# A change to a kernel

A Trainium2 kernel in Tile. Each change is traced through the code before it is run; then its result is given, and at the end why.

## The inputs

From the reference program:

~~~python
D_MODEL = 1024
BATCH = 1
SEQ = 128
DEPTH = 1
DEC_BATCH = 1
DEC_SEQ = 512
PAST_LEN = 128
GRID_W = 64
N_HEADS = 8
HEAD_K = 128
HEAD_V = 128
QK_DIM = N_HEADS * HEAD_K
V_DIM = N_HEADS * HEAD_V
QKV_DIM = 2 * QK_DIM + V_DIM
CHUNK = 64
SHORT_CONV = 5
CONV_DIM = 512
CONV_WIDTH = 31
FF_DIM = ((8 * D_MODEL // 3 + 255) // 256) * 256
IN_DIM = QKV_DIM + V_DIM + 4 * N_HEADS + 2 * CONV_DIM + 2 * D_MODEL
SPLITS = (QKV_DIM, QKV_DIM + V_DIM, QKV_DIM + V_DIM + 4 * N_HEADS,
          QKV_DIM + V_DIM + 4 * N_HEADS + 2 * CONV_DIM)
EPS = 1e-6
kernel_name = "hybrid_deltanet_conformer_diffusion_step"
_first_inputs = setup_inputs
_narrow_inputs = setup_inputs
~~~

The reference program's inputs, by name, type and shape:

~~~text
x_prompt: float32 [1, 128, 1024]
x_sample: float32 [1, 512, 1024]
state_delta: float32 [1, 1, 2, 8, 128, 128]
c: float32 [1, 1024]
c_ctx: float32 [1024]
w_ada: float32 [1, 1024, 6144]
b_ada: float32 [1, 6144]
norm1: float32 [1, 1024]
w_in: float32 [1, 1024, 7200]
conv_qkv: float32 [1, 5, 3072]
a_log: float32 [1, 2, 8]
dt_bias: float32 [1, 2, 8]
norm_o: float32 [1, 128]
w_a_out: float32 [1, 1024, 1024]
conv_dw: float32 [1, 31, 512]
b_dw: float32 [1, 512]
ln_g: float32 [1, 512]
ln_b: float32 [1, 512]
w_b_out: float32 [1, 512, 1024]
w_o: float32 [1, 1024, 1024]
norm2: float32 [1, 1024]
w_gu: float32 [1, 1024, 5632]
w_down: float32 [1, 2816, 1024]
norm_f: float32 [1024]
~~~

## The kernel

This version passes the check below. Parts that the changes do not touch are left out, as marked.

~~~python
import math
from contextlib import ExitStack
from itertools import chain
import concourse.bass as bass
from concourse import mybir
from concourse.masks import make_identity
from concourse._compat import with_exitstack
F32 = mybir.dt.float32
F32R = mybir.dt.float32r
F16 = mybir.dt.float16
I32 = mybir.dt.int32
AF = mybir.ActivationFunctionType
ALU = mybir.AluOpType
PSUM = bass.MemoryType.PSUM
DRAM = bass.MemoryType.DRAM
P = 128
D = 1024
NK = D // P
H = 8
NCH = 5
COLS = 644
HALF = 322
OFF = [0, 130, 258, 386, 514]
SPANS = [(0, 128), (130, 512)]
FF = 2816
NF = FF // P
CW = 31
EPS = 1e-6
NEG = -1.0e30
C_Z, C_AB, C_GLU, C_GATE = 3072, 4096, 4128, 5152
GRP = ((0, 4), (4, 1))
CONV_RATE = 5
PRI_A, PRI_B = 800, 400
def chain_late(make):
    yield from make()
@with_exitstack
def hybrid_step(ctx, tc, I, O, dbg=None):
    nc = tc.nc
    es = ctx.enter_context
    V, S_, G, PE = nc.vector, nc.scalar, nc.gpsimd, nc.tensor
    sb = es(tc.tile_pool(name="sb", bufs=1))
    dr = es(tc.tile_pool(name="dr", bufs=1, space=DRAM))
    ps = es(tc.tile_pool(name="ps", bufs=4, space=PSUM))
    BUFS = {"wr": 2, "wl": 2, "wh": 2, "sub": 3, "H": 4, "K": 4, "Q": 3, "C": 4, "F": 2, "dd": 3, "v2": 3, "S": 1, "y32": 1}
    SIZE = {"wr": 1024, "wl": 1024, "wh": 1024, "sub": 1024, "H": 4 * COLS, "K": 4 * COLS,
            "Q": 4 * COLS, "C": 2 + COLS, "F": COLS, "dd": 256, "v2": 512, "S": 512, "y32": 512}
    def T_(tag, name, dt=F32, cols=None):
        return sb.tile([P, cols or SIZE[tag]], dt, tag=tag, name=name, bufs=BUFS[tag])
    def const(name, shape, dt=F32):
        return sb.tile(list(shape), dt, name=name, bufs=1)
    def mm_ps():
        return ps.tile([P, 512], F32, tag="mm", name="mm")
    def sm_ps(dt=F32):
        return ps.tile([P, 512], dt, tag="sm", name="sm")
    def g3(ap, a):
        return ap.rearrange("p (a b) -> p a b", a=a)
    def bc(ap, shape):
        return ap.to_broadcast(shape)
    def dump(name, ap):
        if dbg is not None and name in dbg:
            nc.sync.dma_start(out=dbg[name], in_=ap.bitcast(F32) if ap.dtype == F32R else ap)
    def split(hi, lo, x, lo_eng=None):
        S_.activation(hi, x, AF.Copy)
        (lo_eng or V).tensor_tensor(out=lo, in0=x, in1=hi.bitcast(F32), op=ALU.subtract)
    def order(ins, before):
        tc.add_manual_dep(ins.ins, before.ins.name,
                          mybir.DependencyInfo(mybir.DependencyClass.NoSync, mybir.DependencyReason.DATA),
                          reason="order")
    def load_w(src, lo_eng=None, after=None):
        a, b = src.shape[1], src.shape[2]
        n = a * b
        wr = T_("wr", "wr")
        ld = nc.sync.dma_start(out=g3(wr[:, :n], a), in_=src)
        if after is not None:
            order(ld, after)
        wh = T_("wh", "wh", F32R)
        wl = T_("wl", "wl", F32R)
        split(wh[:, :n], wl[:, :n], wr[:, :n], lo_eng or G)
        return g3(wh[:, :n], a), g3(wl[:, :n], a)
    def cols_of(w, c0, n=P):
        return w[:, c0:c0 + n].rearrange("(k p) c -> p k c", p=P)
    def proj(w, xh, xl, nk):
        pp = (mm_ps(), mm_ps())
        wh, wl = w
        for kt in range(nk):
            for j, (a, b) in enumerate(((wh, xh), (wh, xl), (wl, xh))):
                for hf in range(2):
                    PE.matmul(pp[hf][:, :HALF], a[:, kt, :],
                              b[kt // 4][:, kt % 4, hf * HALF:(hf + 1) * HALF],
                              start=(kt == 0 and j == 0), stop=(kt == nk - 1 and j == 2))
        return pp
    def halves(pp, ap):
        for hf in range(2):
            yield pp[hf][:, :HALF], ap[:, hf * HALF:(hf + 1) * HALF]
    def rms_scale(out, ss, n):
        V.tensor_scalar(out=out, in0=ss, scalar1=1.0 / n, scalar2=EPS, op0=ALU.mult, op1=ALU.add)
        G.tensor_tensor(out=out, in0=out, in1=bc(mhalf, list(out.shape)), op=ALU.pow)
    x_rows = [I["x_prompt"][0]] + [I["x_sample"][0, 128 * i:128 * i + 128] for i in range(4)]
    w_in, w_ada = I["w_in"][0], I["w_ada"][0]
    wao, wbo, wo, wgu, wd = (I[k][0] for k in ("w_a_out", "w_b_out", "w_o", "w_gu", "w_down"))
    def load_x(n):
        t = T_("Q", f"x{n}")
        x3 = g3(t[:, :2560], NCH)
        c = slice(512 * n, 512 * n + 512)
        nc.sync.dma_start(out=x3[:, 0, :], in_=I["x_prompt"][0][:, c])
        nc.sync.dma_start(out=x3[:, 1:, :], in_=I["x_sample"][0][:, c].rearrange("(i p) c -> p i c", p=P))
        return x3
    rows = T_("dd", "rows")[:, :P]
    G.memset(rows, 0.0)
    for k, (nm, n) in enumerate((("c_ctx", 8), ("c", 8), ("norm1", 8), ("norm2", 8))):
        src = I[nm] if nm == "c_ctx" else I[nm][0]
        nc.sync.dma_start(out=rows[8 * k:8 * k + 8, :], in_=src.rearrange("(a b) -> a b", b=P))
    xs = [load_x(0), load_x(1)]
    ident = const("ident", [P, P])
    make_identity(nc, ident)
    ident16 = const("ident16", [P, P], F16)
    V.tensor_copy(ident16, ident)
    mhalf = const("mhalf", [P, 1])
    G.memset(mhalf, -0.5)
    maskadd = const("maskadd", [P, 2, P])
    off16 = const("off16", [P, 2, P], F16)
    vA = const("colA", [P, 5, 24])
    vB = const("colB", [P, P])
    vC = const("colC", [P, 48])
    modA = const("modA", [P, NK, 2])
    modB = const("modB", [P, NK, 2])
    mod2A = const("mod2A", [P, NK, 2])
    mod2B = const("mod2B", [P, NK, 2])
    sc = const("sc", [P, NK, 32])
    gdr = dr.tile([2, 2, D], F32, name="gdr")
    gcd = dr.tile([2, H, NCH, P], F32, name="gcd")
    ogd = dr.tile([H, P, COLS], F32, name="ogd")
    zd = dr.tile([H, P, COLS], F32, name="zd")
    tgd = dr.tile([2 * NK, P, COLS], F32, name="tgd")
    ucd = dr.tile([4, P, COLS], F32, name="ucd")
    atd = dr.tile([2, 2, NCH, P, 2, P], F32, name="atd")
    pc = sm_ps()
    PE.transpose(pc[:, :P], rows, ident)
    V.tensor_copy(vC[:, :32], pc[:, :32])
    th = const("th", [P, 16])
    S_.activation(th, vC[:, 0:16], AF.Tanh, scale=0.5)
    V.scalar_tensor_tensor(out=th, in0=th, scalar=1.0, in1=vC[:, 0:16], op0=ALU.add, op1=ALU.mult)
    G.memset(sc, 0.0)
    for r in range(2):
        V.tensor_scalar(out=sc[:, :, r], in0=th[:, 8 * r:8 * r + 8], scalar1=0.5, scalar2=None, op0=ALU.mult)
    ss = const("ss", [P, NCH, 2])
    s1 = const("s1", [P, NCH])
    hh = [g3(T_("H", f"hh{q}", F32R), 4) for q in range(2)]
    hl = [g3(T_("H", f"hl{q}", F32R), 4) for q in range(2)]
    xT = [g3(T_("K", f"xT{q}"), 4) for q in range(2)]
    for q in range(2):
        G.memset(xT[q][:, :, 128:130], 0.0)
        G.memset(xT[q][:, :, 642:644], 0.0)
    for n in range(2):
        for i in range(NCH):
            junk = T_("C", "junk")
            S_.activation(junk[:, :512], xs[n][:, i, :], AF.Square, accum_out=ss[:, i, n:n + 1])
    V.tensor_tensor(out=s1, in0=ss[:, :, 0], in1=ss[:, :, 1], op=ALU.add)
    rms_scale(s1, s1, D)
    for n in range(2):
        for i in range(NCH):
            V.tensor_scalar(out=xs[n][:, i, :], in0=xs[n][:, i, :], scalar1=s1[:, i:i + 1], scalar2=None,
                            op0=ALU.mult)
            pt = sm_ps()
            for k in range(4):
                PE.transpose(pt[:, 128 * k:128 * k + 128], xs[n][:, i, 128 * k:128 * k + 128], ident)
            dst = xT[n][:, :, OFF[i]:OFF[i] + P]
            if i % 2 == 0:
                S_.activation(dst, g3(pt, 4), AF.Copy)
            else:
                V.tensor_copy(dst, g3(pt, 4))
    for pr in range(4):
        ws = []
        for j in range(2):
            w = T_("K" if j == 0 else "Q", f"wada{pr}{j}")[:, :2048].rearrange("p (k c) -> p k c", k=NK)
            nc.sync.dma_start(out=w, in_=cols_of(w_ada, 1024 * j + 256 * pr, 256))
            ws.append(w)
        br = T_("dd", "br")[:, :P]
        for g in range(4):
            j, k = g // 2, g % 2
            c0 = 1024 * j + 256 * pr + 128 * k
            nc.sync.dma_start(out=br[32 * g:32 * g + 32, :], in_=I["b_ada"][0, c0:c0 + P].partition_broadcast(32))
        pa = sm_ps()
        for kk in range(NK):
# ... lines 185 to 188 left out
        V.tensor_tensor(out=br, in0=pa[:, :P], in1=br, op=ALU.add)
        pt = sm_ps()
        PE.transpose(pt[:, :P], br, ident)
        for k in range(2):
# ... lines 193 to 196 left out
            xk = xT[kt // 4][:, kt % 4, :]
            for r, (c0, n) in enumerate(SPANS):
                v = xk[:, c0:c0 + n]
                V.tensor_scalar(out=v, in0=v, scalar1=modA[:, kt, r:r + 1], scalar2=modB[:, kt, r:r + 1],
                                op0=ALU.mult, op1=ALU.add)
# ... lines 202 to 210 left out
    split(wabh, wabl, wabr.rearrange("p a b -> p (a b)"))
    pp = proj((g3(wabh, NK), g3(wabl, NK)), hh, hl, NK)
    abT = T_("F", "abT")
    for s, d in halves(pp, abT):
        S_.activation(d, s, AF.Copy)
    rows2 = T_("dd", "rows2")
    G.memset(rows2[96:128, :P], 0.0)
# ... lines 218 to 230 left out
    V.tensor_scalar(out=vB[:, 0:124], in0=pv[:, 128:252], scalar1=0.5, scalar2=None, op0=ALU.mult)
    V.tensor_copy(vB[:, 124:128], pv[:, 252:256])
    V.tensor_scalar(out=vC[:, 32:41], in0=pv[:, 256:265], scalar1=0.5, scalar2=None, op0=ALU.mult)
    NY = NCH * 32
    tx = T_("F", "tx")
    dtb = const("dtb", [P, 16])
    nc.sync.dma_start(out=dtb, in_=I["dt_bias"][0].rearrange("a b -> (a b)").partition_broadcast(P))
    ex = tx[:, :NY + 16]
    nc.sync.dma_start(out=ex[:, NY:], in_=I["a_log"][0].rearrange("a b -> (a b)").partition_broadcast(P))
    y = tx[:, 256:256 + NY].rearrange("p (a b c) -> p a b c", a=NCH, b=2)
    yf = tx[:, 256:256 + NY]
    def exact_exp(out, x, tmp):
        n = x.shape[1]
        k, r, u = (tmp[:, j * n:(j + 1) * n] for j in range(3))
        ki = tmp[:, 3 * n:4 * n].bitcast(I32)
        V.tensor_scalar(out=r, in0=x, scalar1=-87.0, scalar2=87.0, op0=ALU.max, op1=ALU.min)
        V.tensor_scalar(out=k, in0=r, scalar1=1.4426950408889634, scalar2=12582912.0, op0=ALU.mult, op1=ALU.add)
        V.tensor_scalar(out=k, in0=k, scalar1=12582912.0, scalar2=None, op0=ALU.subtract)
        V.scalar_tensor_tensor(out=r, in0=k, scalar=-0.693359375, in1=r, op0=ALU.mult, op1=ALU.add)
        V.scalar_tensor_tensor(out=r, in0=k, scalar=2.12194440e-4, in1=r, op0=ALU.mult, op1=ALU.add)
        V.tensor_scalar(out=ki, in0=k, scalar1=127.0, scalar2=8388608.0, op0=ALU.add, op1=ALU.mult)
        V.tensor_scalar(out=u, in0=r, scalar1=1.0 / math.factorial(7), scalar2=None, op0=ALU.mult)
        for j in range(6, 0, -1):
            V.scalar_tensor_tensor(out=u, in0=u, scalar=1.0 / math.factorial(j), in1=r, op0=ALU.add, op1=ALU.mult)
        V.scalar_tensor_tensor(out=out, in0=u, scalar=1.0, in1=ki.bitcast(F32), op0=ALU.add, op1=ALU.mult)
    for c0, cn in GRP:
        pt = g3(sm_ps(), 4)
        for c in range(cn):
            PE.transpose(pt[:, c, :], abT[:, OFF[c0 + c]:OFF[c0 + c] + P], ident)
        V.tensor_tensor(out=y[:, c0:c0 + cn, 0, :], in0=pt[:, :cn, 0:16], in1=bc(dtb.unsqueeze(1), [P, cn, 16]),
                        op=ALU.add)
        V.tensor_scalar(out=y[:, c0:c0 + cn, 1, :], in0=pt[:, :cn, 32:48], scalar1=-1.0, scalar2=None, op0=ALU.mult)
    V.scalar_tensor_tensor(out=ex[:, :NY], in0=yf, scalar=-1.0, in1=yf, op0=ALU.mult, op1=ALU.min)
    etmp = T_("sub", "etmp")
# ... lines 265 to 267 left out
    V.tensor_scalar(out=u, in0=e, scalar1=2.0, scalar2=None, op0=ALU.add)
    V.reciprocal(out=u, in_=u)
    V.tensor_tensor(out=s, in0=e, in1=u, op=ALU.mult)
    V.tensor_tensor(out=s2, in0=s, in1=s, op=ALU.mult)
    NT = 8
    V.tensor_scalar(out=u, in0=s2, scalar1=1.0 / (2 * NT + 1), scalar2=None, op0=ALU.mult)
    for k in range(NT - 1, 0, -1):
        V.scalar_tensor_tensor(out=u, in0=u, scalar=1.0 / (2 * k + 1), in1=s2, op0=ALU.add, op1=ALU.mult)
    V.scalar_tensor_tensor(out=u, in0=u, scalar=1.0, in1=s, op0=ALU.add, op1=ALU.mult)
    V.tensor_scalar(out=yf, in0=yf, scalar1=0.0, scalar2=None, op0=ALU.max)
    V.scalar_tensor_tensor(out=yf, in0=u, scalar=2.0, in1=yf, op0=ALU.mult, op1=ALU.add)
    gl_ = T_("dd", "gl")
    NG = 2 * H * NCH
    def v4(ap):
        return ap.rearrange("p (d h c) -> p d h c", d=2, h=H)
    g, lb = gl_[:, 0:NG], gl_[:, NG:2 * NG]
    for d in range(2):
        V.scalar_tensor_tensor(out=v4(g)[:, d].rearrange("p h c -> p c h"), in0=y[:, :, 0, 8 * d:8 * d + 8],
                               scalar=-1.0, in1=bc(ex[:, NY + 8 * d:NY + 8 * d + 8].unsqueeze(1), [P, NCH, H]),
                               op0=ALU.mult, op1=ALU.mult)
        V.tensor_scalar(out=v4(lb)[:, d].rearrange("p h c -> p c h"), in0=y[:, :, 1, 8 * d:8 * d + 8],
# ... lines 289 to 293 left out
    for d in range(2):
        sg = 1 if d == 0 else -1
        a, b = (0, -1) if d == 0 else (0, -1)
        G.affine_select(out=tri[:, 0, d, :], in_=tri[:, 0, d, :], pattern=[[sg, P]], compare_op=ALU.is_ge,
                        fill=0.0, base=0, channel_multiplier=-sg)
        G.affine_select(out=tri[:, 1, d, :], in_=tri[:, 1, d, :], pattern=[[-sg, P]], compare_op=ALU.is_gt,
                        fill=0.0, base=0, channel_multiplier=sg)
        G.affine_select(out=tri[:, 2, d, :], in_=tri[:, 2, d, :], pattern=[[0, P]], compare_op=ALU.is_ge,
                        fill=0.0, base=(63 if d == 0 else -64), channel_multiplier=-sg)
        G.affine_select(out=maskadd[:, d, :], in_=maskadd[:, d, :], pattern=[[sg, P]], compare_op=ALU.is_ge,
                        fill=NEG, base=0, channel_multiplier=-sg)
        o4 = off16[:, d, :].rearrange("p (b r) -> p b r", b=4)
        G.affine_select(out=o4, in_=o4, pattern=[[32 * sg, 4], [0, 32]], compare_op=ALU.is_gt, fill=0.0,
                        base=(0 if d == 0 else -31), channel_multiplier=-sg)
    V.tensor_tensor(out=tri[:, 2], in0=tri[:, 0], in1=tri[:, 2], op=ALU.subtract)
    dec = const("dec", [P, 3, NG])
    bcol, neg_eg = const("bcol", [P, NG]), const("neg_eg", [P, NG])
    gc = const("gc", [P, NG])
    pg = sm_ps()
    for d in range(2):
# ... lines 314 to 320 left out
    V.tensor_tensor(out=bcol, in0=lb, in1=gc, op=ALU.subtract)
    V.tensor_copy(dec[:, 0, :], pg[:, 0:80])
    V.tensor_tensor(out=dec[:, 1, :], in0=pg[:, 80:160], in1=lb, op=ALU.add)
# ... lines 324 to 328 left out
    V.tensor_scalar(out=neg_eg, in0=dec[:, 0, :], scalar1=-1.0, scalar2=None, op0=ALU.mult)
    neg_eg, bcol = v4(neg_eg), v4(bcol)
    pt = sm_ps()
# ... lines 332 to 335 left out
    dump("gc", gc)
    L16 = [const(f"L16{i}", [P, 4, P], F16) for i in range(9)]
    XA = [const(f"XA{i}", [P, 4, P], F16) for i in range(5)]
    XB = [const(f"XB{i}", [P, 4, P], F16) for i in range(5)]
    for t in XB:
        G.memset(t, 0.0)
    def proj_in(col, after=None):
        return proj(load_w(cols_of(w_in, col), after=after), hh, hl, NK)
    def conv_silu(pp, ct, out):
        ci = T_("C", "ci")
        G.memset(ci[:, 0:2], 0.0)
        for s, d in halves(pp, ci[:, 2:]):
            S_.activation(d, s, AF.Copy)
        acc = T_("C", "acc")
        n = 642
        for s, d in halves(pp, acc):
            S_.activation(d, s, AF.Copy, scale=vA[:, 2, ct:ct + 1])
        for k in (0, 1, 3, 4):
            V.scalar_tensor_tensor(out=acc[:, :n], in0=ci[:, k:k + n], scalar=vA[:, k, ct:ct + 1],
                                   in1=acc[:, :n], op0=ALU.mult, op1=ALU.add)
        S_.activation(ci[:, :n], acc[:, :n], AF.Tanh, scale=0.5)
        out = acc if out is None else out
        V.scalar_tensor_tensor(out=out[:, :n], in0=ci[:, :n], scalar=1.0, in1=acc[:, :n], op0=ALU.add, op1=ALU.mult)
        return out
    def t_chunks(src, fn):
        for c0, cn in GRP:
            pt = g3(sm_ps(), 4)
            for c in range(cn):
                PE.transpose(pt[:, c, :], src(c0 + c), ident)
            fn(c0, cn, pt[:, :cn, :])
    sj = const("sj", [P, P], F16)
    class Head:
        pass
    def head_qkv(h, T):
        kt_ = T_("K", "K")
        k3 = kt_.rearrange("p (a b) -> p a b", a=4)
        T.q2 = k3[:, 0, :]
        T.kT, T.ktok, T.vtok = (k3[:, j, :640].rearrange("p (c i) -> p c i", c=NCH) for j in (1, 2, 3))
        ssq = sb.tile([P, 2, NCH], F32, tag="ssq", name="ssq", bufs=4)
        T.rn = rn = sb.tile([P, 2, NCH], F32, tag="rn", name="rn", bufs=4)
        got = G.memset(k3[:, 3, 640:], 0.0)
        def take(j, keep):
            def fn(c0, cn, pt):
                for c in range(cn):
                    S_.activation(sj, pt[:, c, :], AF.Square, accum_out=ssq[:, j, c0 + c:c0 + c + 1])
                if keep is not None:
                    S_.activation(keep[:, c0:c0 + cn, :], pt, AF.Copy)
            return fn
        def norm(j):
            V.tensor_scalar(out=rn[:, j], in0=ssq[:, j], scalar1=4 * EPS, scalar2=None, op0=ALU.add)
            G.tensor_tensor(out=rn[:, j], in0=rn[:, j], in1=bc(mhalf, [P, NCH]), op=ALU.pow)
        k2 = conv_silu(proj_in(1024 + 128 * h, got), 8 + h, None)
        flush()
        yield 7.0
        pp = proj_in(128 * h, got)
        t_chunks(lambda c: k2[:, OFF[c]:OFF[c] + P], take(1, T.ktok))
        norm(1)
        V.tensor_tensor(out=T.ktok, in0=T.ktok, in1=bc(rn[:, 1, :].unsqueeze(2), [P, NCH, P]), op=ALU.mult)
        conv_silu(pp, h, T.q2)
        yield 9.0
        pp = proj_in(2048 + 128 * h, got)
        t_chunks(lambda c: T.q2[:, OFF[c]:OFF[c] + P], take(0, None))
        norm(0)
        t_chunks(lambda c: T.ktok[:, c, :],
                 lambda c0, cn, pt: S_.activation(T.kT[:, c0:c0 + cn, :], pt, AF.Copy))
        v2 = conv_silu(pp, 16 + h, None)
        late.append(lambda: t_chunks(
            lambda c: v2[:, OFF[c]:OFF[c] + P],
            lambda c0, cn, pt: S_.activation(T.vtok[:, c0:c0 + cn, :], pt, AF.Copy, scale=0.5)))
        yield 9.0
    late = []
    def flush():
        while late:
            late.pop(0)()
    def v5(t):
        return t[:, :2560].rearrange("p (d h c i) -> p d h c i", d=2, h=2, c=NCH)
    def pair_prep(p, TT, R, ready):
        Bt = T_("Q", "Bt")
        Bn = v5(Bt)
        Bf = Bt[:, :2560].rearrange("p (n i) -> p n i", n=20)
        for j_ in range(2):
            h = 2 * p + j_
            while not ready(h):
                yield 0
            T = TT[j_]
            cs = {}
            for c in range(NCH):
                dd = g3(T_("dd", "dd"), 2)
                cs[c] = dd
                nc.sync.dma_start(out=dd, in_=gcd[:, h, c].partition_broadcast(P))
                G.tensor_tensor(out=dd, in0=dd, in1=maskadd, op=ALU.add)
                for d in range(2):
                    S_.activation(dd[:, d, :], dd[:, d, :], AF.Exp, bias=bcol[:, d, h, c:c + 1])
            for c0 in range(0, NCH, 2):
                pt = g3(sm_ps(), 4)
                cc = range(c0, min(c0 + 2, NCH))
                for c in cc:
                    j = 2 * (c - c0)
                    PE.matmul(pt[:, j, :], T.kT[:, c, :], T.kT[:, c, :], start=True, stop=True)
                    PE.matmul(pt[:, j + 1, :], T.kT[:, c, :], T.q2[:, OFF[c]:OFF[c] + P], start=True, stop=True)
                for c in cc:
                    j = 2 * (c - c0)
                    V.scalar_tensor_tensor(out=Bn[:, :, j_, c, :], in0=bc(pt[:, j:j + 1, :], [P, 2, P]), scalar=-1.0,
                                           in1=cs[c], op0=ALU.mult, op1=ALU.mult)
                    V.tensor_tensor(out=cs[c], in0=bc(pt[:, j + 1:j + 2, :], [P, 2, P]), in1=cs[c], op=ALU.mult)
                    nc.sync.dma_start(out=atd[p % 2, :, c, :, j_, :].rearrange("d p i -> p d i"), in_=cs[c])
            for d in range(2):
                v = Bn[:, d, j_]
                G.affine_select(out=v, in_=v, pattern=[[0, NCH], [1, P]], compare_op=ALU.not_equal, fill=-1.0,
                                base=0, channel_multiplier=-1)
            yield 12.0
        Cc = T_("sub", "Cc").rearrange("p (n c) -> p n c", n=32)
        G.memset(Cc[:, 20:, :], 0.0)
        for b in range(4):
            r = slice(32 * b, 32 * b + 32)
            S_.activation(Cc[r, 0:10, :], Bf[r, 0:10, 32 * b:32 * b + 32], AF.Copy)
            V.transpose(out=Cc[r, 10:20, :], in_=Bf[r, 10:20, 32 * b:32 * b + 32])
        M = T_("sub", "M").rearrange("p (n c) -> p n c", n=32)
        V.transpose(out=M, in_=Cc.rearrange("p n c -> p c n"))
        Xf = T_("sub", "X")
        X = Xf.rearrange("p (n c) -> p n c", n=32)
        G.affine_select(out=X, in_=M, pattern=[[1, 32], [-1, 32]], compare_op=ALU.is_gt, fill=0.0, base=0,
                        channel_multiplier=0)
        tmp = sb.tile([P, 256], F32, tag="stmp", name="stmp", bufs=1)
        for j in range(1, 31):
            n = 31 - j
            t = tmp[:, :n * j].rearrange("p (r c) -> p r c", r=n)
            (V if p < 2 else G).tensor_tensor(out=t, in0=bc(M[:, j + 1:, j:j + 1], [P, n, j]), in1=bc(X[:, j:j + 1, 0:j], [P, n, j]),
                            op=ALU.mult)
            (V if p < 2 else G).tensor_tensor(out=X[:, j + 1:, 0:j], in0=X[:, j + 1:, 0:j], in1=t, op=ALU.add)
        G.memset(Xf[:, 0:1024:33], 1.0)
        T1 = T_("sub", "T1").rearrange("p (n c) -> p n c", n=32)
        T2 = T_("sub", "T2").rearrange("p (n c) -> p n c", n=32)
        V.transpose(out=T1, in_=X.rearrange("p r c -> p c r"))
        V.transpose(out=T2, in_=X)
        R.Bt, R.Bn, R.T1, R.T2 = Bt, Bn, T1, T2
        yield 25.0
    def pair_inverse(R):
        Bt, Bn, T1, T2 = R.Bt, R.Bn, R.T1, R.T2
        groups = [((0, 4, k % 2, 4 * (k // 2)),) for k in range(4)] + [((0, 2, 0, 8), (2, 2, 1, 8))]
        for k, parts in enumerate(groups):
            G.memset(XA[k], 0.0)
            for o, cnt, d, n0 in parts:
                n0 += 10 * d
                for b in range(4):
                    r = slice(32 * b, 32 * b + 32)
                    for dst, src in ((XA[k], T1 if d == 0 else T2), (XB[k], T2 if d == 0 else T1)):
                        S_.activation(dst[r, o:o + cnt, 32 * b:32 * b + 32],
                                      src[r, :, n0:n0 + cnt].rearrange("p o n -> p n o"), AF.Copy)
            yield 2.0
        Bd = Bt[:, :2560].rearrange("p (d n i) -> p d n i", d=2, n=10)
        def invert(k):
            xa, xb = XA[k], XB[k]
            ct, a, atr = L16[3 * k:3 * k + 3]
            zt, a2, yt, rr = ct, xa, atr, a
            if k < 4:
                d, n0 = k % 2, 4 * (k // 2)
                B4, off = Bd[:, d, n0:n0 + 4, :], off16[:, d:d + 1, :]
                shape = [P, 4, P]
                def v(t):
                    return t
            else:
                B4, off = Bd[:, :, 8:10, :], off16.unsqueeze(2)
                shape = [P, 2, 2, P]
                def v(t):
                    return t.rearrange("p (a b) i -> p a b i", a=2)
            blocks = [B4[:, j, :] if k < 4 else B4[:, j // 2, j % 2, :] for j in range(4)]
            G.tensor_tensor(out=v(ct), in0=B4, in1=bc(off, shape), op=ALU.mult)
            yield
            def mm4(lhs, rhs):
                pt = g3(sm_ps(), 4)
                for j in range(4):
                    PE.matmul(pt[:, j, :], lhs[j], rhs[:, j, :], start=True, stop=True)
                return pt
            def l4(t):
                return [t[:, j, :] for j in range(4)]
            S_.activation(a, mm4(l4(ct), xa), AF.Copy)
            S_.activation(atr, mm4(l4(xa), ct), AF.Copy)
            yield
            V.tensor_tensor(out=zt, in0=mm4(l4(a), xb), in1=xb, op=ALU.add)
            S_.activation(a2, mm4(l4(atr), a), AF.Copy)
            yield
            V.tensor_tensor(out=yt, in0=mm4(l4(a2), zt), in1=zt, op=ALU.add)
# ... lines 519 to 522 left out
            y32 = g3(T_("y32", "y32"), 4)
            S_.activation(y32, ptr, AF.Copy)
            V.tensor_tensor(out=rr, in0=mm4(blocks, y32), in1=bc(ident.unsqueeze(1), [P, 4, P]), op=ALU.add)
            yield
            V.tensor_tensor(out=B4, in0=v(mm4(l4(rr), yt)), in1=v(yt), op=ALU.add)
            yield
        lanes = [invert(k) for k in range(5)]
        while lanes:
            for ln in list(lanes):
                if next(ln, 0) == 0:
                    lanes.remove(ln)
                else:
                    yield 1.5
        R.Y1 = Bn
    def pair_scan(p, TT, R):
        Y1 = R.Y1
        R.oacc = oacc = sb.tile([P, 2, NCH, P], F32, tag="oacc", name="oacc", bufs=1)
        S = None
        seen = set()
        DJ = [(d, j) for d in range(2) for j in range(2)]
        def q4(ap):
            return ap.rearrange("p (d j i) -> p d j i", d=2, j=2)
        for step in range(NCH):
            ck = (0, 0) if step == 0 else (step, NCH - step)
            first = step == 0
            at = q4(aux_at[step % 2])
            for d in range(2):
                nc.sync.dma_start(out=at[:, d], in_=atd[p % 2, d, ck[d]])
            if step == 1:
                S = q4(T_("S", "S"))
                for d in range(2):
                    nc.sync.dma_start(out=S[:, d], in_=I["state_delta"][0, 0, d, 2 * p:2 * p + 2]
                                      .rearrange("h k v -> k h v"))
            if not first:
                r = q4(T_("v2", "r"))
                pr = q4(sm_ps())
                for d, j in DJ:
                    PE.matmul(pr[:, d, j, :], TT[j].kT[:, ck[d], :], S[:, d, j, :], start=True, stop=True)
                for d, j in DJ:
                    c, h = ck[d], 2 * p + j
                    V.scalar_tensor_tensor(out=r[:, d, j, :], in0=pr[:, d, j, :], scalar=neg_eg[:, d, h, c:c + 1],
                                           in1=TT[j].vtok[:, c, :], op0=ALU.mult, op1=ALU.add)
                pq = q4(sm_ps())
                for d, j in DJ:
                    PE.matmul(pq[:, d, j, :], TT[j].q2[:, OFF[ck[d]]:OFF[ck[d]] + P], S[:, d, j, :],
                              start=True, stop=True)
                for d, j in DJ:
                    c, h = ck[d], 2 * p + j
                    if (j, c) not in seen:
                        seen.add((j, c))
                        S_.activation(oacc[:, j, c, :], pq[:, d, j, :], AF.Copy, scale=eg[:, d, h, c:c + 1])
# ... lines 574 to 611 left out
    def pair_out(p, TT, R):
        oacc = R.oacc
        so = sb.tile([P, 3, 2, NCH], F32, tag="so", name="so", bufs=2)
        sso, cq, fo = so[:, 0], so[:, 1], so[:, 2]
        for j in range(2):
            for c in range(NCH):
                S_.activation(sj, oacc[:, j, c, :], AF.Square, accum_out=sso[:, j, c:c + 1])
            V.tensor_scalar(out=cq[:, j, :], in0=TT[j].rn[:, 0, :], scalar1=128.0 ** -0.5, scalar2=None, op0=ALU.mult)
        V.tensor_tensor(out=fo, in0=cq, in1=cq, op=ALU.mult)
        V.tensor_tensor(out=fo, in0=fo, in1=sso, op=ALU.mult)
        V.tensor_scalar(out=fo, in0=fo, scalar1=1.0 / 128, scalar2=EPS, op0=ALU.mult, op1=ALU.add)
        G.tensor_tensor(out=fo, in0=fo, in1=bc(mhalf.unsqueeze(2), [P, 2, NCH]), op=ALU.pow)
        V.tensor_tensor(out=fo, in0=fo, in1=cq, op=ALU.mult)
        for j in range(2):
            V.tensor_tensor(out=oacc[:, j], in0=oacc[:, j], in1=bc(fo[:, j].unsqueeze(2), [P, NCH, P]), op=ALU.mult)
        yield 3.0
        for j in range(2):
            t = T_("C", "onT")
            G.memset(t[:, 128:130], 0.0)
            G.memset(t[:, 642:644], 0.0)
            pl = sm_ps()
            for c in range(1, NCH):
                PE.transpose(pl[:, 128 * c - 128:128 * c], oacc[:, j, c, :], ident)
            S_.activation(t[:, 130:642], pl, AF.Copy, scale=vC[:, 40:41])
            pl = sm_ps()
            PE.transpose(pl[:, :P], oacc[:, j, 0, :], ident)
            S_.activation(t[:, 0:128], pl[:, :P], AF.Copy, scale=vC[:, 40:41])
            nc.sync.dma_start(out=ogd[2 * p + j], in_=t[:, :COLS])
            yield 4.0
    def tap(k, t4):
        return vB[:, 4 * k + t4:4 * k + t4 + 1]
    def glu(t4):
        conv_some(1000)
        u = T_("F", "u")
        tu = T_("C", "tu")[:, :COLS]
        for s, d in halves(proj_in(C_GLU + 512 + 128 * t4), tu):
            S_.activation(d, s, AF.Tanh, scale=0.5)
        yield 7.0
        for hf, (s, d) in enumerate(halves(proj_in(C_GLU + 128 * t4), u)):
            V.scalar_tensor_tensor(out=d, in0=tu[:, hf * HALF:(hf + 1) * HALF], scalar=1.0, in1=s,
                                   op0=ALU.add, op1=ALU.mult)
        conv_q.append(glu_conv(t4, u))
        yield 7.0
    def glu_conv(t4, u):
        acc = T_("F", "uacc")
        V.tensor_scalar(out=acc, in0=u, scalar1=tap(15, t4), scalar2=vB[:, 124 + t4:125 + t4],
                        op0=ALU.mult, op1=ALU.add)
# ... lines 659 to 676 left out
    conv_q = []
    def conv_some(n):
        while n > 0 and conv_q:
            if next(conv_q[0], 0) is None:
                n -= 1
            else:
                conv_q.pop(0)
    def gate_z(h):
        pz = proj_in(C_Z + 128 * h)
        t = T_("C", "tz")[:, :COLS]
        for s, d in halves(pz, t):
            S_.activation(d, s, AF.Tanh, scale=0.5)
        for s, d in halves(pz, t):
            V.scalar_tensor_tensor(out=d, in0=d, scalar=1.0, in1=s, op0=ALU.add, op1=ALU.mult)
        nc.sync.dma_start(out=zd[h], in_=t)
        yield 7.0
    def gate_m(m):
        t = T_("C", "tgt")[:, :COLS]
        for s, d in halves(proj_in(C_GATE + 128 * m), t):
            S_.activation(d, s, AF.Tanh, scale=0.5)
        nc.sync.dma_start(out=tgd[m], in_=t)
        yield 7.0
    def ada_round(r):
        pa = sm_ps()
        for kt in range(NK):
            for hf in range(2):
                w = T_("sub", "wada")
                c0 = 2048 * r + 1024 * hf
                nc.sync.dma_start(out=w, in_=w_ada[128 * kt:128 * kt + 128, c0:c0 + 1024])
                for g in range(2):
                    gg = 2 * hf + g
                    PE.matmul(pa[32 * gg:32 * gg + 32, :], sc[:, kt, :], w[:, 512 * g:512 * g + 512],
                              start=(kt == 0), stop=(kt == NK - 1), tile_position=(0, 32 * gg))
            if kt % 2 == 1:
                yield 4.0
        br = T_("C", "br")[:, :512]
        for g in range(4):
            c0 = 2048 * r + 512 * g
            nc.sync.dma_start(out=br[32 * g:32 * g + 32, :], in_=I["b_ada"][0, c0:c0 + 512].partition_broadcast(32))
        V.tensor_tensor(out=br, in0=pa, in1=br, op=ALU.add)
        pt = g3(sm_ps(), 4)
        for cc in range(4):
            PE.transpose(pt[:, cc, :], br[:, 128 * cc:128 * cc + 128], ident)
        for q in range(2):
            if r == 1:
                V.tensor_copy(mod2B[:, 4 * q:4 * q + 4, :], pt[:, :, 64 + 32 * q:66 + 32 * q])
                nc.sync.dma_start(out=gdr[0, :, 512 * q:512 * q + 512], in_=br[32 * q:32 * q + 2, :])
            else:
                V.scalar_tensor_tensor(out=mod2A[:, 4 * q:4 * q + 4, :], in0=pt[:, :, 32 * q:32 * q + 2], scalar=1.0,
                                       in1=bc(vC[:, 24 + 4 * q:28 + 4 * q].unsqueeze(2), [P, 4, 2]),
                                       op0=ALU.add, op1=ALU.mult)
                nc.sync.dma_start(out=gdr[1, :, 512 * q:512 * q + 512], in_=br[64 + 32 * q:66 + 32 * q, :])
        yield 4.0
    def conv_branch():
        conv_some(1000)
        uc = g3(T_("H", "uc"), 4)
        for t4 in range(4):
            nc.sync.dma_start(out=uc[:, t4, :], in_=ucd[t4])
        for i in range(NCH):
            pt = sm_ps()
            for t4 in range(4):
                PE.transpose(pt[:, 128 * t4:128 * t4 + 128], uc[:, t4, OFF[i]:OFF[i] + P], ident)
            st = sb.tile([P, 10], F32, tag="st", name="st", bufs=2)
            V.bn_stats(out=st[:, 0:6], in_=pt)
            V.bn_aggr(out=st[:, 6:8], in_=st[:, 0:6])
            V.tensor_scalar(out=st[:, 8:9], in0=st[:, 7:8], scalar1=EPS, scalar2=None, op0=ALU.add)
            G.tensor_tensor(out=st[:, 8:9], in0=st[:, 8:9], in1=mhalf, op=ALU.pow)
            z = T_("v2", "zn")
            V.tensor_scalar(out=z, in0=pt, scalar1=st[:, 6:7], scalar2=st[:, 8:9], op0=ALU.subtract, op1=ALU.mult)
            p2 = sm_ps()
            for t4 in range(4):
                PE.transpose(p2[:, 128 * t4:128 * t4 + 128], z[:, 128 * t4:128 * t4 + 128], ident)
            for t4 in range(4):
                S_.activation(uc[:, t4, OFF[i]:OFF[i] + P], p2[:, 128 * t4:128 * t4 + 128], AF.Identity,
                              scale=vC[:, 32 + t4:33 + t4], bias=vC[:, 36 + t4:37 + t4])
            yield 1.5
        G.memset(uc[:, :, 128:130], 0.0)
        G.memset(uc[:, :, 642:644], 0.0)
        sh = [g3(T_("H", "sh", F32R), 4)]
        sl = [g3(T_("H", "sl", F32R), 4)]
        for t4 in range(4):
            t = T_("F", "tsw")
            S_.activation(t, uc[:, t4, :], AF.Tanh)
            V.scalar_tensor_tensor(out=t, in0=t, scalar=1.0, in1=uc[:, t4, :], op0=ALU.add, op1=ALU.mult)
            split(sh[0][:, t4, :], sl[0][:, t4, :], t)
        dump("sconv", sh[0])
        yield 4.0
        for m in range(NK):
            tb = T_("F", "tb")
            nc.sync.dma_start(out=tb, in_=tgd[NK + m])
            for s, d in halves(proj(load_w(cols_of(wbo, 128 * m)), sh, sl, 4), tb):
                V.scalar_tensor_tensor(out=d, in0=d, scalar=1.0, in1=s, op0=ALU.add, op1=ALU.mult)
            nc.sync.dma_start(out=tgd[NK + m], in_=tb)
            yield 4.0
    aux = T_("Q", "aux")
    aux_at = [aux[:, 512 * k:512 * k + 512] for k in range(2)]
    L16 += [aux[:, 1024 + 256 * k:1280 + 256 * k].bitcast(F16).rearrange("p (a b) -> p a b", a=4) for k in range(6)]
    TT = [Head() for _ in range(H)]
    Rs = [Head() for _ in range(4)]
    gates = [gate_z(h) for h in range(H)] + [gate_m(m) for m in range(16)]
    fill = [*gates[:14], glu(0), *gates[14:17], glu(1), *gates[17:20], glu(2), *gates[20:22], glu(3), *gates[22:]]
    fill = chain(*fill)
    done = set()
    def with_priority(gen, off):
        while True:
            with tc.high_priority(offset=off):
                w = next(gen, None)
            if w is None:
                return
            yield w
    def scans():
        for p in range(4):
            T2 = TT[2 * p:2 * p + 2]
            while ("inverse", p) not in done:
                yield 0
            yield from with_priority(pair_scan(p, T2, Rs[p]), PRI_A)
            done.add(("scan", p))
            yield from with_priority(pair_out(p, T2, Rs[p]), PRI_A)
    def preps():
        for p in range(4):
            while p >= 2 and ("scan", p - 2) not in done:
                yield 0
            yield from with_priority(pair_prep(p, TT[2 * p:2 * p + 2], Rs[p], lambda h: ("head", h) in done), PRI_B)
            done.add(("prep", p))
    def inverses():
        for p in range(4):
            while ("prep", p) not in done:
                yield 0
            yield from with_priority(pair_inverse(Rs[p]), PRI_B)
            done.add(("inverse", p))
    def mains():
        for p in range(4):
            while p >= 2 and ("scan", p - 2) not in done:
                w = next(fill, None)
                flush()
                if w is not None:
                    conv_some(CONV_RATE)
                yield w or 0
            for j in range(2):
                for w in head_qkv(2 * p + j, TT[2 * p + j]):
                    conv_some(CONV_RATE)
                    yield w
                done.add(("head", 2 * p + j))
            flush()
        for w in chain(fill, conv_branch(), ada_round(1)):
            conv_some(CONV_RATE)
            yield w
    live = [[g(), 0.0] for g in (scans, inverses, preps, mains)]
    while live:
        st = min(live, key=lambda t: t[1])
        w = next(st[0], None)
        if w is None:
            live.remove(st)
        elif w > 0:
            st[1] += w
        else:
            st[1] = min(t[1] for t in live if t is not st) + 0.01
    oh = [g3(T_("K", f"oh{q}", F32R), 4) for q in range(2)]
    ol = [g3(T_("K", f"ol{q}", F32R), 4) for q in range(2)]
    for h in range(H):
        t = T_("C", "zin")[:, :COLS]
        nc.sync.dma_start(out=t, in_=zd[h])
        on = T_("C", "on")[:, :COLS]
        nc.sync.dma_start(out=on, in_=ogd[h])
        V.tensor_tensor(out=on, in0=on, in1=t, op=ALU.mult)
        split(oh[h // 4][:, h % 4, :], ol[h // 4][:, h % 4, :], on)
    adas = ada_round(2)
    mh = [g3(T_("H", f"mh{q}", F32R), 4) for q in range(2)]
    ml = [g3(T_("H", f"ml{q}", F32R), 4) for q in range(2)]
    for m in range(NK):
        ta, tb = T_("C", "ta")[:, :COLS], T_("F", "tb")
        nc.sync.dma_start(out=ta, in_=tgd[m])
        nc.sync.dma_start(out=tb, in_=tgd[NK + m])
        for s, d in halves(proj(load_w(cols_of(wao, 128 * m)), oh, ol, NK), ta):
            V.scalar_tensor_tensor(out=d, in0=d, scalar=1.0, in1=s, op0=ALU.add, op1=ALU.mult)
        V.tensor_tensor(out=ta, in0=ta, in1=tb, op=ALU.add)
        split(mh[m // 4][:, m % 4, :], ml[m // 4][:, m % 4, :], ta)
        next(adas, 0)
    for _ in adas:
        pass
# ... lines 857 to 862 left out
    V.tensor_scalar(out=g1b, in0=g1b, scalar1=0.5, scalar2=None, op0=ALU.mult)
# ... lines 864 to 868 left out
    def acc_ps():
        return [sm_ps() if i < 4 else mm_ps() for i in range(NCH)]
    def tok_proj(w, row0, nk, n, xh, xl, done, tail, lo_eng=None):
        acc = acc_ps()
        ng = (nk + 1) // 2
        ws = {}
        def mms(i, q):
            c = slice(OFF[i], OFF[i] + P)
            wh, wl = ws[q]
            for k2 in range(wh.shape[1]):
                kt = 2 * q + k2
                for j, (a, b) in enumerate(((xh, wh), (xh, wl), (xl, wh))):
                    PE.matmul(acc[i], a[kt // 4][:, kt % 4, c], b[:, k2, :], start=(kt == 0 and j == 0),
                              stop=(kt == nk - 1 and j == 2))
        for q in range(ng):
            r0 = row0 + 256 * q
# ... lines 885 to 889 left out
        for i in range(NCH):
            for q in range(ng - tail, ng):
                mms(i, q)
            done(i, acc[i])
    def residual(gb_, n, i, pt):
        t = T_("C", "tr")[:, :512]
        xv = x1[n][:, i, :]
        V.tensor_tensor(out=t, in0=pt, in1=gb_[:, 0 if i == 0 else 1, 512 * n:512 * n + 512], op=ALU.mult)
        V.tensor_tensor(out=xv, in0=xv, in1=t, op=ALU.add)
        return t, xv
    def sumsq(t, xv, n, i):
        S_.activation(t, xv, AF.Square, accum_out=ss[:, i, n:n + 1])
        if n == 1:
            s = s1[:, i:i + 1]
            V.tensor_tensor(out=s, in0=ss[:, i, 0:1], in1=ss[:, i, 1:2], op=ALU.add)
            rms_scale(s, s, D)
    def after_wo(n):
        def done(i, pt):
            t, xv = residual(g1b, n, i, pt)
            sumsq(t, xv, n, i)
            if n == 0:
                return
            r = 0 if i == 0 else 1
            c = slice(OFF[i], OFF[i] + P)
            for q in range(2):
                xn = T_("v2", "xn")
                V.tensor_scalar(out=xn, in0=x1[q][:, i, :], scalar1=s1[:, i:i + 1], scalar2=None, op0=ALU.mult)
                pt2 = mm_ps()
                for k in range(4):
                    PE.transpose(pt2[:, 128 * k:128 * k + 128], xn[:, 128 * k:128 * k + 128], ident)
                hf = T_("S" if q == 0 else "y32", "hf")
                for k in range(4):
                    kk = 4 * q + k
                    src, dst = pt2[:, 128 * k:128 * k + 128], hf[:, 128 * k:128 * k + 128]
                    if k % 2 == 0:
                        V.tensor_scalar(out=dst, in0=src, scalar1=mod2A[:, kk, r:r + 1],
                                        scalar2=mod2B[:, kk, r:r + 1], op0=ALU.mult, op1=ALU.add)
                    else:
                        S_.activation(dst, src, AF.Identity, scale=mod2A[:, kk, r:r + 1],
                                      bias=mod2B[:, kk, r:r + 1])
                split(h2h[q][:, :, c], h2l[q][:, :, c], g3(hf, 4))
        return done
    for n in range(2):
        tok_proj(wo, 0, NK, n, mh, ml, after_wo(n), 2)
# ... lines 934 to 940 left out
    def after_down(n, last):
        def done(i, pt):
            t, xv = residual(g2b, n, i, pt)
            if not last:
# ... lines 945 to 970 left out
_INS = ["x_prompt", "x_sample", "state_delta", "c", "c_ctx", "w_ada", "b_ada", "norm1", "w_in",
        "conv_qkv", "a_log", "dt_bias", "norm_o", "w_a_out", "conv_dw", "b_dw", "ln_g", "ln_b",
        "w_b_out", "w_o", "norm2", "w_gu", "w_down", "norm_f"]
_OUTS = {"y_prompt": (1, 128, 1024), "y_sample": (1, 512, 1024),
         "new_state_delta": (1, 1, 2, 8, 128, 128)}
def kernel(**inputs):
# ... lines 977 to 982 left out
    for name in _INS:
        a = np.ascontiguousarray(inputs[name])
        arrays["in_" + name] = a
        ins[name] = nc.dram_tensor("in_" + name, a.shape, mybir.dt.from_np(a.dtype), kind="ExternalInput").ap()
    for name, shape in _OUTS.items():
        outs[name] = nc.dram_tensor("out_" + name, shape, F32, kind="ExternalOutput").ap()
# ... lines 989 to 993 left out
~~~

## The check

Each version is built for the chip and then run in the instruction-level simulator with its race detector on. The run must end, and the outputs must be finite and agree with the reference within bounds. A version can fail by a data race, a semaphore race, a deadlock, NaN or inf, wrong values, a read of memory that it has not written, or a refusal by the build. The simulator fills memory that was never written with NaN and refuses most reads of bytes that still belong to an earlier tile. Tile gives a tile its slot at its first write; tiles of one tag take their slots in the order in which the code first writes them, while other ready work may be reordered; a deadlock over slots is found when the kernel is built.

## Change 1, to the kernel above

~~~diff
--- before.py
+++ after.py
@@ -133,11 +133,12 @@
     zd = dr.tile([H, P, COLS], F32, name="zd")
     tgd = dr.tile([2 * NK, P, COLS], F32, name="tgd")
     ucd = dr.tile([4, P, COLS], F32, name="ucd")
+    hd = dr.tile([4, 4, P, COLS], F32, name="hd")
     atd = dr.tile([2, 2, NCH, P, 2, P], F32, name="atd")
     pc = sm_ps()
     PE.transpose(pc[:, :P], rows, ident)
     V.tensor_copy(vC[:, :32], pc[:, :32])
-    th = const("th", [P, 16])
+    th = T_("v2", "th")[:, :16]
     S_.activation(th, vC[:, 0:16], AF.Tanh, scale=0.5)
     V.scalar_tensor_tensor(out=th, in0=th, scalar=1.0, in1=vC[:, 0:16], op0=ALU.add, op1=ALU.mult)
     G.memset(sc, 0.0)
@@ -366,14 +367,28 @@
     sj = const("sj", [P, P], F16)
     class Head:
         pass
+    def chunked(ap):
+        return ap[:, :640].rearrange("p (c i) -> p c i", c=NCH)
+    def head_tile(T):
+        k3 = T_("K", "K").rearrange("p (a b) -> p a b", a=4)
+        T.q2 = k3[:, 0, :]
+        T.kT, T.ktok, T.vtok = (chunked(k3[:, j, :]) for j in (1, 2, 3))
+        return k3
+    def head_load(h, T):
+        k3 = head_tile(T)
+        nc.sync.dma_start(out=k3[:, 0, :642], in_=hd[h - 4, 0, :, :642])
+        for j in (1, 2, 3):
+            nc.sync.dma_start(out=k3[:, j, :640], in_=hd[h - 4, j, :, :640])
     def head_qkv(h, T):
-        kt_ = T_("K", "K")
-        k3 = kt_.rearrange("p (a b) -> p a b", a=4)
-        T.q2 = k3[:, 0, :]
-        T.kT, T.ktok, T.vtok = (k3[:, j, :640].rearrange("p (c i) -> p c i", c=NCH) for j in (1, 2, 3))
-        ssq = sb.tile([P, 2, NCH], F32, tag="ssq", name="ssq", bufs=4)
-        T.rn = rn = sb.tile([P, 2, NCH], F32, tag="rn", name="rn", bufs=4)
-        got = G.memset(k3[:, 3, 640:], 0.0)
+        spill = h >= 4
+        ssq = sb.tile([P, 2, NCH], F32, tag="ssq", name="ssq", bufs=2)
+        T.rn = rn = sb.tile([P, 2, NCH], F32, tag="rn", name="rn", bufs=8)
+        got = None
+        if not spill:
+            got = G.memset(head_tile(T)[:, 3, 640:], 0.0)
+        def save(j, ap, n=640):
+            if spill:
+                nc.sync.dma_start(out=hd[h - 4, j, :, :n], in_=ap[:, :n])
         def take(j, keep):
             def fn(c0, cn, pt):
                 for c in range(cn):
@@ -388,20 +403,31 @@
         flush()
         yield 7.0
         pp = proj_in(128 * h, got)
-        t_chunks(lambda c: k2[:, OFF[c]:OFF[c] + P], take(1, T.ktok))
+        ktf = T_("F", "ktok") if spill else None
+        ktok = chunked(ktf) if spill else T.ktok
+        t_chunks(lambda c: k2[:, OFF[c]:OFF[c] + P], take(1, ktok))
         norm(1)
-        V.tensor_tensor(out=T.ktok, in0=T.ktok, in1=bc(rn[:, 1, :].unsqueeze(2), [P, NCH, P]), op=ALU.mult)
-        conv_silu(pp, h, T.q2)
+        V.tensor_tensor(out=ktok, in0=ktok, in1=bc(rn[:, 1, :].unsqueeze(2), [P, NCH, P]), op=ALU.mult)
+        save(2, ktf)
+        q2 = conv_silu(pp, h, None if spill else T.q2)
+        save(0, q2, 642)
         yield 9.0
         pp = proj_in(2048 + 128 * h, got)
-        t_chunks(lambda c: T.q2[:, OFF[c]:OFF[c] + P], take(0, None))
+        t_chunks(lambda c: q2[:, OFF[c]:OFF[c] + P], take(0, None))
         norm(0)
-        t_chunks(lambda c: T.ktok[:, c, :],
-                 lambda c0, cn, pt: S_.activation(T.kT[:, c0:c0 + cn, :], pt, AF.Copy))
+        ktT = T_("F", "kT") if spill else None
+        kT = chunked(ktT) if spill else T.kT
+        t_chunks(lambda c: ktok[:, c, :],
+                 lambda c0, cn, pt: S_.activation(kT[:, c0:c0 + cn, :], pt, AF.Copy))
+        save(1, ktT)
         v2 = conv_silu(pp, 16 + h, None)
-        late.append(lambda: t_chunks(
-            lambda c: v2[:, OFF[c]:OFF[c] + P],
-            lambda c0, cn, pt: S_.activation(T.vtok[:, c0:c0 + cn, :], pt, AF.Copy, scale=0.5)))
+        def values():
+            vf = T_("F", "vtok") if spill else None
+            vtok = chunked(vf) if spill else T.vtok
+            t_chunks(lambda c: v2[:, OFF[c]:OFF[c] + P],
+                     lambda c0, cn, pt: S_.activation(vtok[:, c0:c0 + cn, :], pt, AF.Copy, scale=0.5))
+            save(3, vf)
+        late.append(values)
         yield 9.0
     late = []
     def flush():
@@ -456,7 +482,7 @@
         X = Xf.rearrange("p (n c) -> p n c", n=32)
         G.affine_select(out=X, in_=M, pattern=[[1, 32], [-1, 32]], compare_op=ALU.is_gt, fill=0.0, base=0,
                         channel_multiplier=0)
-        tmp = sb.tile([P, 256], F32, tag="stmp", name="stmp", bufs=1)
+        tmp = sb.tile([P, 240], F32, tag="stmp", name="stmp", bufs=1)
         for j in range(1, 31):
             n = 31 - j
             t = tmp[:, :n * j].rearrange("p (r c) -> p r c", r=n)
@@ -794,8 +820,12 @@
             yield from with_priority(pair_out(p, T2, Rs[p]), PRI_A)
     def preps():
         for p in range(4):
-            while p >= 2 and ("scan", p - 2) not in done:
-                yield 0
+            if p >= 2:
+                while ("scan", p - 2) not in done or ("saved", 2 * p + 1) not in done:
+                    yield 0
+                for h in (2 * p, 2 * p + 1):
+                    head_load(h, TT[h])
+                    done.add(("head", h))
             yield from with_priority(pair_prep(p, TT[2 * p:2 * p + 2], Rs[p], lambda h: ("head", h) in done), PRI_B)
             done.add(("prep", p))
     def inverses():
@@ -804,23 +834,25 @@
                 yield 0
             yield from with_priority(pair_inverse(Rs[p]), PRI_B)
             done.add(("inverse", p))
+    def heads(h0, h1):
+        for h in range(h0, h1):
+            yield from head_qkv(h, TT[h])
+            if h < 4:
+                flush()
+                done.add(("head", h))
+            else:
+                late.append(lambda h=h: done.add(("saved", h)))
+    def both(a, b):
+        for w in a:
+            yield w
+            w = next(b, None)
+            if w is not None:
+                yield w
     def mains():
-        for p in range(4):
-            while p >= 2 and ("scan", p - 2) not in done:
-                w = next(fill, None)
-                flush()
-                if w is not None:
-                    conv_some(CONV_RATE)
-                yield w or 0
-            for j in range(2):
-                for w in head_qkv(2 * p + j, TT[2 * p + j]):
-                    conv_some(CONV_RATE)
-                    yield w
-                done.add(("head", 2 * p + j))
+        for w in chain(heads(0, 4), both(heads(4, 8), fill), fill, conv_branch(), ada_round(1)):
+            yield w
             flush()
-        for w in chain(fill, conv_branch(), ada_round(1)):
             conv_some(CONV_RATE)
-            yield w
     live = [[g(), 0.0] for g in (scans, inverses, preps, mains)]
     while live:
         st = min(live, key=lambda t: t[1])
~~~

### Trace

1. The diff, hunk by hunk.
- New DRAM tile `hd` [4,4,P,644]; `th` moves from a constant to tag "v2" (3 slots of 512 columns).
- `head_tile` and `head_load` are new. The loader fills a "K" slot (4 slots) from `hd`.
- `head_qkv`: for h >= 4 there is no K tile and `got` is None. ssq goes from 4 to 2 bufs and rn from 4 to 8.
- The spilled ktok, kT and vtok go in tag "F" (2 slots), q2 in tag "C" (4 slots), then each to `hd` by `save`.
- `stmp` shrinks from 256 to 240 columns.
- `preps` waits for scan p-2 and ("saved", 2p+1), then loads. `heads` and `both` are new, and `mains` is rewritten with `flush()` and `conv_some` after each yield.

2. Space. `th` as a constant was 16*4 = 64 bytes; `stmp` loses 16*4 = 64 bytes. rn gains four and ssq loses two, net two tiles of 10*4 = 40 bytes, 64 each if rounded to 32-byte units. That is +128 - 128 = 0, or a saving if unrounded. `hd` is in DRAM. Nothing grows.

3. Is 240 enough for `tmp[:, :n * j]` with n = 31 - j? j=1 gives 30, j=15 gives 16*15 = 240, j=16 gives 15*16 = 240, j=30 gives 30. The maximum is exactly 240, so every slice is in bounds.

4. `th`: written by Tanh over all 16 columns from vC[:, 0:16], read by the STT and by the two `tensor_scalar` into sc. The slot then frees for `r`, `zn` and `xn`. No printed later line reads `th`.

5. Are all loaded bytes of `hd` written? The loader reads row 0 at :642 and rows 1..3 at :640.
- Row 0 comes from `save(0, q2, 642)`. `q2` is `acc` returned by `conv_silu(..., None)`, whose last STT writes `out[:, :n]`, n = 642, gap columns 128:130 included.
- Rows 2, 1 and 3 come from F tiles of 644 columns. `GRP` = (0,4),(4,1) writes chunks 0..4, which is 640 columns. `save` copies 640.
- Readers of q2 reach OFF[4]+128 = 642; `chunked` stops at 640. Columns 640:644 of K rows 1..3, and 642:644 of row 0, stay unwritten for loaded heads, and no printed reader names them. The omitted pair_scan lines cannot be checked, but the views they get for rows 1..3 end at 640.

6. For h < 4, `ktf`, `ktT` and `vf` are None. Does `save` slice None? It slices only under `if spill:`, so no. `q2 = conv_silu(pp, h, T.q2)` returns T.q2, because the function returns `out`. T.q2 is set by `head_tile(T)` before that.

7. Is the load emitted after all saves? Head 5 by hand: at its third yield `values` is in `late`; `mains` resumes with `flush()`, so vtok is produced and `save(3, vf)` is emitted. `both` then yields one fill step. Next, head_qkv ends, `late.append(... ("saved", 5))` happens, head 6 starts, and its inner `flush()` marks it. For head 7 the mark is flushed after the next fill yield. Head 4's saves are earlier than head 5's. The default `h=h` binds the right number. Each load therefore follows its saves in the code, and the DRAM tile gives the tracked write-to-read dependency with a completion wait, which the Trainium skill's DMA page requires for a DMA that reads what an earlier one wrote.

8. K slots. Heads 0..3 take four. Loads of 4 and 5 come when ("scan", 0) is in done, so every reader of the K tiles of heads 0 and 1 (head_qkv itself, pair_prep and pair_scan of pair 0) is already emitted. `pair_out` uses only `TT[j].rn`. Loads of 6 and 7 follow scan 1 alike. The fifth K write waits only for earlier work, and no earlier work waits for it.

9. rn: heads 4..7 now write their statistics while `pair_out(0)` may not have run. With 4 bufs the rotation could have been tied to later code; 8 bufs give each head its own. ssq is consumed inside the same head by norm(1) and norm(0), so two suffice.

10. F slots: can u and uacc of a half-emitted `glu_conv` block ktok? `glu` holds both slots over many conv_some steps. Fill items pulled by `both`: four heads with three yields each give 12 pulls. The fill begins with `gates[:14]`, each with one yield, so pulls 1..12 take gates 0..11. `glu(0)` starts only at item 15, after the heads are finished and head 7's vtok is flushed. conv_q is empty while the spilled heads use F.
Within heads: ktok(4), kT(4), vtok(4), ktok(5)... kT(4) takes the second slot beside ktok(4); vtok(4) takes ktok's after its transposes and DMA; ktok(5) takes kT's. Each wait is on an earlier finished producer. abT and tx are used up before.

11. C slots. Step 1 writes ci, k2; a gate writes tz; step 2 reads k2 and writes ci, q2; a gate writes tz; step 3 reads q2 and writes ci, v2; flush reads v2. At a yield at most one head tile is waiting for later code (k2, q2 or v2), leaving three for tz or onT, which end in a DMA. `conv_silu` needs two. No circle appears.

12. PSUM. `proj` holds two of four "mm" banks and each head or gate step consumes its pair before its yield, since `conv_silu(pp, ...)` precedes it. `ada_round(1)` holds one "sm" bank over yields, as it did; the unthrottled `mains` could bring it nearer the scans. By weights, mains totals about 100+100+224+44+20 while the pair chain ends near 400, so overlap is unlikely. Its waits on "sub" slots are for tiles such as T1 and T2, released by pair_inverse copies that use no "sm" bank; `br` also takes a "C" slot before the bank is read.

13. "H": `uc` in `conv_branch` needs an hh/hl slot. All proj_in users (heads and fill) precede it in `chain`, so no later proj_in reads hh. The ending of `mains` keeps that order.

14. Generator loop: can all generators yield 0 for ever? mains never yields 0, so heads always finish; preps(2) needs scan 0, which needs only pair 0. The final one alive is scans, whose conditions are met by then. `both` ends with its first argument and leaves the remaining fill for the next chain item; its None test loses no step. `got` None means load_w adds no order, and heads 4..7 have no K slot to wait for.

15. Engines: every new copy is SBUF to DRAM or back on `nc.sync`, float32 on both sides, with partitions in dim 0. The PSUM reads into F tiles are ScalarE activations. All are legal.

16. Weighing. The riskiest new access is the spilled tiles in tag "F", with the `hd` reload behind them. It closes by `gates[:14]` against 12 pulls, and by the ("saved", 2 * p + 1) wait. No fault is found; what remains is an unseen tail in pair_scan or glu_conv. The forecast is that the version passes.

Verdict before the run: it passes the check (chance of passing: 87 in 100).

### Result

The version passed the check.

## Why change 1 passed

A near version produced NaN or inf:

~~~text
NonfiniteError: hd_100 has 81920 nan elements, 100%
~~~

From that version to this one:

~~~diff
--- before.py
+++ after.py
@@ -822,5 +822,5 @@
         for p in range(4):
             if p >= 2:
-                while ("scan", p - 2) not in done:
+                while ("scan", p - 2) not in done or ("saved", 2 * p + 1) not in done:
                     yield 0
                 for h in (2 * p, 2 * p + 1):
@@ -841,4 +841,6 @@
                 flush()
                 done.add(("head", h))
+            else:
+                late.append(lambda h=h: done.add(("saved", h)))
     def both(a, b):
         for w in a:
~~~

`head_load` could most easily run too early: it reads DRAM tile `hd`, which `save` fills for the spilled heads. Tile orders a read behind writes the code has already issued; it cannot wait for a write issued later. Two conditions hold here when `preps` calls the loader: pair p-2's scan, the last reader of its K tiles, is traced, and the pair's saves are traced, which the read of `hd` needs. `("saved", 2 * p + 1) not in done` supplies the second. The mark is appended to `late` only after `head_qkv` ends, so `values`, with its `save(3, vf)`, is popped first. Head 2p is spilled before head 2p+1, so one mark covers both.

The near version waited only for `("scan", p - 2)`. Its message says `hd_100 has 81920 nan elements, 100%`. 81920 is 128 * 640, one whole plane loaded with `:640`, so row 1, 2 or 3; row 0 would give 128 * 642 = 82176. The loader had overtaken a save. Likely it was a plane saved after row 0: row 1 (kT) or row 3 (vtok). The message names neither head nor row.

The deciding rule comes from the code's trace order and the message, which shows never-written memory as NaN. On a chip the same early load would fetch whatever the DRAM held (not run).

The trace in hindsight. The forecast was right. Step 7 decided it: it followed head 5's third yield, `flush()`, `save(3, vf)` and the later mark, and closed the risk the near version shows. Recounts hold: 16*15 = 240 in step 3, four heads times three yields = 12 pulls in step 10, and 100+100+224+44+20 in step 12 as rounded weights.

Step 12's "the pair chain ends near 400" is a guess, since pair_scan and pair_inverse are partly left out. Step 14's "The final one alive is scans" is unproved and sits badly with step 12, whose sum of 488 for `mains` exceeds 400. The pass settles that no slot deadlock or empty `min` arose in this build, and that the unseen pair_scan lines cause no failing read of the unwritten tail columns.

To carry over. When a change spills tiles to DRAM and separate generators emit the save and the reload, check that the reload is gated on a mark set after the last deferred save, not only on the slot becoming free.
